# A change to a kernel

A Trainium2 kernel in raw Bass. Each change is traced through the code before it is run; then its result is given, and at the end why.

## The inputs

From the reference program:

~~~python
D_MODEL = 1024
BATCH = 1
SEQ = 128
DEPTH = 2
DEC_BATCH = 1
DEC_SEQ = 512
PAST_LEN = 128
GRID_W = 64
N_HEADS = 16
N_KV_HEADS = 4
HEAD_DIM = D_MODEL // N_HEADS
AXIS_DIM = HEAD_DIM // 2
ROPE_THETA = 10000.0
Q_BLOCK = 128
N_ATTN_LAYERS = (DEPTH + 1) // 2
N_CONV_LAYERS = DEPTH // 2
CONV_W = 3
PEER_HEADS = 8
N_KEYS = 128
N_EXPERTS = N_KEYS * N_KEYS
D_KEY = 256
D_KEY_HALF = D_KEY // 2
PEER_TOPK = 16
TOK_BLOCK = 128
N_MOD = 6
EPS = 1e-6
kernel_name = "hybrid_dit_gqa_shortconv_peer_step"
_drawn_inputs = setup_inputs
def setup_inputs(seed: int = 0) -> dict:
    key = jax.random.key(seed)
    ks = jax.random.split(key, 24)
    f32 = jnp.float32
    D = D_MODEL
    nrm = lambda k, shape, s: jax.random.normal(k, shape, f32) * s
    qkv_cols = (N_HEADS + 2 * N_KV_HEADS) * HEAD_DIM
    return {
        "x_prompt": nrm(ks[0], (BATCH, SEQ, D), 1.0),
        "x_sample": nrm(ks[1], (DEC_BATCH, DEC_SEQ, D), 1.0),
        "cache_k": nrm(ks[2], (DEC_BATCH, N_ATTN_LAYERS, PAST_LEN, N_KV_HEADS, HEAD_DIM), 1.0),
        "cache_v": nrm(ks[3], (DEC_BATCH, N_ATTN_LAYERS, PAST_LEN, N_KV_HEADS, HEAD_DIM), 1.0),
        "c": nrm(ks[4], (DEC_BATCH, D), 1.0),
        "c_ctx": nrm(ks[5], (D,), 1.0),
        "w_ada": nrm(ks[6], (DEPTH, D, N_MOD * D), 0.5 * D ** -0.5),
        "b_ada": nrm(ks[7], (DEPTH, N_MOD * D), 0.02),
        "norm_mix": 1.0 + nrm(ks[8], (DEPTH, D), 0.02),
        "norm_ffn": 1.0 + nrm(ks[9], (DEPTH, D), 0.02),
        "norm_final": 1.0 + nrm(ks[10], (D,), 0.02),
        "w_qkv": nrm(ks[11], (N_ATTN_LAYERS, D, qkv_cols), D ** -0.5),
        "q_gain": 1.0 + nrm(ks[12], (N_ATTN_LAYERS, HEAD_DIM), 0.02),
        "k_gain": 1.0 + nrm(ks[13], (N_ATTN_LAYERS, HEAD_DIM), 0.02),
        "w_o": nrm(ks[14], (N_ATTN_LAYERS, N_HEADS * HEAD_DIM, D), (N_HEADS * HEAD_DIM) ** -0.5),
        "w_bcx": nrm(ks[15], (N_CONV_LAYERS, D, 3 * D), D ** -0.5),
        "conv_w": nrm(ks[16], (N_CONV_LAYERS, CONV_W, D), CONV_W ** -0.5),
        "conv_b": nrm(ks[17], (N_CONV_LAYERS, D), 0.02),
        "w_conv_out": nrm(ks[18], (N_CONV_LAYERS, D, D), D ** -0.5),
        "w_pq": nrm(ks[19], (DEPTH, D, PEER_HEADS * D_KEY), D ** -0.5),
        "sub_keys": nrm(ks[20], (DEPTH, PEER_HEADS, 2, N_KEYS, D_KEY_HALF), D_KEY_HALF ** -0.5),
        "u_exp": nrm(ks[21], (DEPTH, N_EXPERTS, D), D ** -0.5),
        "v_exp": nrm(ks[22], (DEPTH, N_EXPERTS, D), PEER_HEADS ** -0.5),
    }
def setup_inputs(seed=0):
    import zlib
    import numpy as np
    out = dict(_drawn_inputs(seed))
    spreads = {}
    factors = {'cache_k': 5.233,
     'cache_v': 4.45,
     'norm_mix': 2.99,
     'norm_ffn': 4.348,
     'norm_final': 8.329,
     'q_gain': 8.0,
     'k_gain': 2.833,
     'conv_b': 27.588}
    for name, (base, spread) in spreads.items():
        noise = np.random.default_rng([zlib.crc32(name.encode()), seed]).standard_normal(out[name].shape)
        drawn = base * np.exp(spread * noise) if base else spread * noise
        out[name] = __import__('jax').numpy.asarray(drawn.astype(out[name].dtype))
    for name, factor in factors.items():
        out[name] = (out[name] * factor).astype(out[name].dtype)
    return out
~~~

## The kernel

This version passes the check below. Parts that the changes do not touch are left out, as marked.

~~~python
import math
import numpy as np
import concourse.bass as bass
from concourse import mybir
P = 128
ALU = mybir.AluOpType
ACT = mybir.ActivationFunctionType
F32 = mybir.dt.float32
F32R = mybir.dt.float32r
U32 = mybir.dt.uint32
AX_X = mybir.AxisListType.X
D = 1024
DJ = D // P
NS = 512
NP = 128
NT = NS + NP
TT = NT // P
DEPTH = 2
HEADS, KVH, HD = 16, 4, 64
GRID_W = 64
PH, NKEY, TOPK = 8, 128, 16
HC = PH * 2
PICKS = PH * TOPK
EPS = 1e-6
LOWEST = -3.0e38
RAW = 4
# ... lines 27 to 32 stand in the diff
          ("bcx", N_BCX), ("co", N_CO), ("pq1", N_PQ), ("dense1", 2 * NB_E)]
RAW_AT, SPLIT_AT, PROJ_AT = {}, {}, {}
_raw = _split = _proj = 0
# ... lines 36 to 40 left out
RING = 4
PAIRS = DEPTH * N_ADA // 2
PAIR_0 = N_FIRST // 2
QKV_PAIR = {k: (PAIR_0 + k - 2,) for k in range(2, N_QKV)}
WO_PAIR = {k: (PAIR_0 + 10 + 2 * k, PAIR_0 + 11 + 2 * k) for k in range(7)}
# ... lines 46 to 71 stand in the diff
    def sb(name, shape, dt, at=None):
        size = int(np.prod(shape[1:])) * 4
        if at is None:
            at = off[0]
            off[0] += size
        return nc.alloc_sbuf_tensor_at(name, shape, dt, offset=at), at
    X, at_X = sb("X", [P, DJ, NT], F32)
    H, at_H = sb("H", [P, DJ, NT], F32)
    HH, at_HH = sb("HH", [P, DJ, NT], F32R)
    HL, _ = sb("HL", [P, DJ, NT], F32R)
    BIG, at_BIG = sb("BIG", [P, HC, NT], F32)
    RW, _ = sb("RW", [P, RAW, DJ, P], F32)
    SH, _ = sb("SH", [P, 2, DJ, P], F32R)
    SL, _ = sb("SL", [P, 2, DJ, P], F32R)
    SK, at_SK = sb("SK", [P, HC, NKEY], F32)
    CO, _ = sb("CO", [P, C_ALL], F32)
    CAND, at_CAND = sb("CAND", [P, PH, TOPK, TOPK], F32)
    WK, at_WK = sb("WK", [P, HC, NKEY], F32)
    HTOK, at_HTOK = sb("HTOK", [P, D], F32)
    ACC, _ = sb("ACC", [P, D], F32)
    small, _ = sb("small", [P, 768], F32)
    at_small = [off[0] - 3072]
    def tiny(name, n, dt=F32, shape=None):
        t, _ = sb(name, shape or [P, n], dt, at=at_small[0])
# ... lines 96 to 98 left out
    M = tiny("M", 192, shape=[P, DEPTH, N_ADA, 2])
    GS = tiny("GS", 64, shape=[P, DEPTH, 2, DJ, 2])
# ... lines 101 to 112 left out
    V16, _ = sb("V16", [P, HC, TOPK], F32)
    I16, _ = sb("I16", [P, HC, TOPK], U32)
    TS, _ = sb("TS", [P, PH, TOPK], F32)
    PO, _ = sb("PO", [P, PH, TOPK], U32)
# ... lines 117 to 126 stand in the diff
    QB, _ = sb("QB", [P, 2, NT], F32, at=at_CAND)
    SC, _ = sb("SC", [P, TT, HC, NKEY], F32, at=at_BIG)
    ROWS, _ = sb("ROWS", [P, RING, D], F32, at=at_BIG)
    GT, _ = sb("GT", [P, 2, NKEY, TG], F32, at=at_X)
    OH, _ = sb("OH", [P, 2, 2, 4, P], F32, at=at_H)
# ... lines 132 to 138 stand in the diff
    SQ, _ = sb("SQ", [P, 2, NT], F32, at=at_H)
    RN, _ = sb("RN", [P, 2, NT], F32, at=at_H + 2 * NT * 4)
    TR, _ = sb("TR", [P, 2, NS], F32, at=at_H + 4 * NT * 4)
    PR = [sb(f"PR{k}", [P, 2, NT], F32, at=at_H + at * NT * 4)[0] for k, at in enumerate((1, 5))]
    PT, _ = sb("PT", [P, 2, NT], F32, at=at_H + 3 * NT * 4)
    KC, _ = sb("KC", [P, 2, P], F32, at=at_CAND)
    VC, _ = sb("VC", [P, 2 * P], F32, at=at_CAND + 1024)
    SQR, _ = sb("SQR", [P, 3, NT], F32, at=at_WK)
    HH2, _ = sb("HH2", [P, DJ, NT], F32R, at=at_BIG + DJ * NT * 4)
    HL2, _ = sb("HL2", [P, DJ, NT], F32R, at=at_H)
    GC, _ = sb("GC", [P, NT], F32, at=at_WK)
    UU, _ = sb("UU", [P, NT], F32, at=at_WK + 2560)
    CC, _ = sb("CC", [P, NT], F32, at=at_CAND)
    RR, _ = sb("RR", [P, NT], F32, at=at_CAND + 2560)
    PS = nc.alloc_psum_tensor("PS", [P, 8, 512], F32)
    PSf = PS[:].rearrange("p b n -> p (b n)")
# ... lines 155 to 163 left out
    MEAN, HEADM, SWAP, ID = (CO[:, c:c + P] for c in (C_MEAN, C_HEAD, C_SWAP, C_ID))
    IOTA = CO[:, C_IOTA:C_IOTA + NKEY]
    HTOK_PS = PSf[:, 1024:2048]
    IOTA_PS = PSf[:, 2048:2048 + NKEY]
# ... lines 168 to 173 stand in the diff
    sk_in = sem("sk_in")
    raw_in = [sem(f"raw_in{k}") for k in range(RAW)]
# ... lines 176 to 186 left out
        sem(n) for n in ("hsq_done", "hvar_done", "hrt_done", "hq_done", "hrot_done", "hrope_done"))
    score_done, nb_done, exp_done, p_done, pt_done, ptc_done, pv_done, o_done = (
        sem(n) for n in ("score_done", "nb_done", "exp_done", "p_done", "pt_done",
                         "ptc_done", "pv_done", "o_done"))
# ... lines 191 to 193 left out
    sc_ps, sc_done = sem("sc_ps"), sem("sc_done")
    x_saved, x_back = sem("x_saved"), sem("x_back")
# ... lines 196 to 201 stand in the diff
    a_done, g_done, acc_done, yt_done, peer_done = (
        sem(n) for n in ("a_done", "g_done", "acc_done", "yt_done", "peer_done"))
    y_done, out_done = sem("y_done"), sem("out_done")
    pick_ready, pick_ps, pick_done = sem("pick_ready"), sem("pick_ps"), sem("pick_done")
    oh_eq, oh_ready = sem("oh_eq"), sem("oh_ready")
    gq_done = sem("gq_done")
    gt_done = sem("gt_done")
    gw_done = [sem(f"gw_done{k}") for k in range(2)]
    gb_in = [sem(f"gb_in{k}") for k in range(2)]
    ge_out = [sem(f"ge_out{k}") for k in range(4)]
    gl_in = [sem(f"gl_in{k}") for k in range(4)]
    a_prod = sem("a_prod")
    gelu_done = sem("gelu_done")
    w_done = sem("w_done")
    wh_done = sem("wh_done")
    wl_done = sem("wl_done")
    v_prod = sem("v_prod")
# ... lines 219 to 232 left out
    def _(sp):
# ... lines 234 to 238 left out
        def chunk(c):
# ... lines 240 to 242 left out
            sp.dma_start(RW[:, c % RAW], wstream[at]).then_inc(raw_in[c % RAW], 16)
        def pair(i):
            n = i - PAIR_0
            if n > 1:
                sp.wait_ge(aw_used, n - 1)
            sp.dma_start(AW[n % 2][:], wpairs[n]).then_inc(aw_in[n % 2], 16)
        def keys(l):
            sp.wait_ge(aw_used, (WO_PAIR[6][1], BCX_PAIR[17][0])[l] + 1 - PAIR_0)
            sp.dma_start(SK[:], subk[l]).then_inc(sk_in, 16)
        for k in range(RAW):
            chunk(k)
        sp.dma_start(CO[:, 0:C_COS], consts[:, 0:C_COS]).then_inc(const_in, 16)
        sp.dma_start(X[:], xT).then_inc(x_in, 16)
        for c in range(RAW, N_FIRST):
            chunk(c)
        def save_x(l):
            sp.wait_ge(xn_done, (2 * l + 2) * DJ)
            sp.dma_start(x_dram, X[:]).then_inc(x_saved, 16)
        def experts(l):
            r0 = RAW_AT[f"dense{l}"]
            def expert_chunk(r):
                if r < 2 * NB_E:
                    src = u_blocks[l][r] if r < NB_E else v_blocks[l][r - NB_E]
                    sp.wait_ge(raw_used, r0 + r + 1 - RAW)
# ... lines 267 to 280 stand in the diff
                    sp.wait_ge(w_done, l * NB_E + GROUP * (gb - 1))
                sp.dma_start(GB[gb % 2][:], g_dram[:, :, gb * GROUP:(gb + 1) * GROUP].rearrange("g p i t -> p g i t")
                             ).then_inc(gb_in[gb % 2], 16)
            def load_gelu(n):
                if n < NB_E:
# ... lines 286 to 302 stand in the diff
            for n in range(NB_E):
                if n < 2:
# ... lines 305 to 311 left out
                if n == NB_E - 16:
                    sp.dma_start(X[:], x_dram).then_inc(x_back, 16)
        for k in range(N_QKV):
            chunk(RAW_AT["qkv"] + k)
            if k == 3:
                sp.dma_start(CO[:, C_COS:], consts[:, C_COS:]).then_inc(axes_in, 16)
# ... lines 318 to 347 left out
    def _(pool):
        def split_low(name, n):
            s0 = SPLIT_AT[name]
            with pool.Fori(0, n // RAW) as i:
                for k in range(RAW):
                    pool.wait_ge(hi_done, i * RAW + (s0 + k + 1))
                    nc.gpsimd.tensor_tensor(SL[:, k % 2], RW[:, k], SH[:, k % 2].bitcast(F32),
                                            ALU.subtract).then_inc(raw_used, 1)
        def experts(l):
            s0 = SPLIT_AT[f"dense{l}"]
            def low(r):
                if r < 2 * NB_E:
# ... lines 360 to 385 stand in the diff
        for name, n in (("bcx", N_BCX), ("co", N_CO), ("pq1", N_PQ)):
            split_low(name, n)
        experts(1)
    @block.tensor
    def _(pe):
        mm = nc.tensor.matmul
        def modulation(name, first=0, end=N_ADA):
# ... lines 393 to 433 left out
        def pairs_at(table, k):
            first = min(p for t in table.values() for p in t)
# ... lines 436 to 475 left out
        def project(name, first, n, hi=HH, lo=HL, norm=None, pairs={}):
# ... lines 477 to 581 left out
        def project_scores(l, name):
            pe.wait_ge(sk_in, 16 * (l + 1))
            pe.wait_ge(mod_done, 3 + l)
            def scores_of(k):
                par = k % 2
                pe.wait_ge(evac_done, 2 + PROJ_AT[name] + k + 1)
                pe.wait_ge(sc_done, 2 + l * HC + k - 1)
# ... lines 589 to 598 left out
            scores_of(N_PQ - 1)
        def experts(l, name):
            project_scores(l, name)
            for j in range(DJ):
                last = nc.tensor.transpose(PSf[:, 1024 + j * P:1024 + (j + 1) * P], H[:, j, NS:NT], ID)
# ... lines 604 to 609 stand in the diff
                if t > 0:
                    pe.wait_ge(pick_done, l * 4 + t)
                for q, src in enumerate((I12[:, 0], I12[:, 1], G[:].rearrange("p h k -> p (h k)"))):
# ... lines 613 to 619 stand in the diff
                    at = 3072 + par * 512 + q * P
                    last = mm(PSf[:, at:at + P], OH[:, par, 0, q], OH[:, par, 1, q], start=True, stop=True)
                last.then_inc(gq_done, 1)
            def u_product(n):
                pe.wait_ge(raw_used, r0 + n + 1)
# ... lines 625 to 631 stand in the diff
                for k in range(4):
                    pe.wait_ge(raw_used, i * 4 + (r0 + NB_E + k + 1))
                    pe.wait_ge(wl_done, i * 4 + (l * NB_E + k + 1))
                    for dj in range(DJ):
# ... lines 636 to 656 stand in the diff
            for j in range(DJ):
                last = nc.tensor.transpose(PSf[:, 1024 + j * P:1024 + (j + 1) * P], ACC[:, j * P:(j + 1) * P], ID)
            last.then_inc(yt_done, 1)
# ... lines 660 to 669 left out
    def _(act):
        def split_high(name, g, k, s):
            act.wait_ge(raw_in[k], g * 16 + 16)
            act.wait_ge(proj_done, s + 1)
            nc.scalar.copy(SH[:, k % 2], RW[:, k]).then_inc(hi_done, 1)
        def split_chunk(name, k):
            split_high(name, RAW_AT[name] // RAW + k // RAW, k % RAW, PROJ_AT[name] + k)
        def pairs_out(table, k):
            for place, i in enumerate(table.get(k, ())):
# ... lines 679 to 681 left out
                nc.scalar.copy(MR[:, i % 2], PSf[:, at:at + 256]).then_inc(row_copied, 1)
# ... lines 683 to 714 left out
        def norm(n):
            if n < 4:
                act.wait_ge(mod_done, n + 1)
            for j in range(DJ):
# ... lines 719 to 723 left out
                for s, (a, b) in enumerate(((NS, NT), (0, NS))):
                    nc.scalar.activation(H[:, j, a:b], H[:, j, a:b], ACT.Identity,
                                         scale=GS[:, n // 2, f, j, s:s + 1],
# ... lines 727 to 729 left out
        def copy_rows(name, first=0, end=N_ADA):
# ... lines 731 to 778 left out
        def turned(n):
            w = key_tiles(n) * P
            for half in range(2):
                act.wait_ge(pt_done, 2 * n + half + 1)
                nc.scalar.copy(PT[:, half, 0:min(w, NS)],
                               PSf[:, 2048 + half * 512:2048 + half * 512 + min(w, NS)]).then_inc(ptc_done, 1)
# ... lines 785 to 800 left out
        turned(len(UNITS) - 1)
        out_high(len(UNITS) - 1)
        residual("wo", 1, "pq")
        def experts(l, name):
            norm(2 * l + 1)
            def scores_out(k):
                act.wait_ge(sc_ps, l * HC + k + 1)
                at = 2048 + (k % 2) * 1024
                nc.scalar.copy(SC[:, :, k], PSf[:, at:at + NT].rearrange("p (s n) -> p s n", n=NKEY)).then_inc(sc_done, 1)
            for k in range(2, N_PQ):
# ... lines 811 to 813 left out
            for k in range(N_PQ - 3, N_PQ):
                scores_out(k)
            r0, g0 = RAW_AT[f"dense{l}"], RAW_AT[f"dense{l}"] // RAW
            def high(r):
                act.wait_ge(raw_in[r % RAW], 16 * (g0 + r // RAW + 1))
                if r < 2:
                    act.wait_ge(proj_done, 2 + PROJ_AT[name] + N_PQ)
                elif r < NB_E + 2:
                    act.wait_ge(a_prod, l * NB_E + r - 1)
                else:
                    act.wait_ge(v_prod, l * NB_E + r - NB_E - 1)
                nc.scalar.copy(SH[:, r % 2], RW[:, r % RAW]).then_inc(hi_done, 1)
            def gelu(n):
# ... lines 827 to 836 stand in the diff
                    act.wait_ge(gw_done[tg % 2], 16 * (tg // 2))
                out = GT[:, tg % 2, :, (g % 4) * 4:(g % 4) * 4 + 4].rearrange("p i t -> p t i")
# ... lines 839 to 848 stand in the diff
                nc.scalar.activation(G[:], G[:], ACT.Exp).then_inc(sm_out, 1)
            def picks_out(t):
                act.wait_ge(pick_ps, l * 4 + t + 1)
                nc.scalar.copy(PK[:, t % 2].rearrange("p q t -> p (q t)"), PSf[:, 2560:2560 + 3 * P]).then_inc(pick_done, 1)
            def w_high(n):
                if n < NB_E:
# ... lines 855 to 876 stand in the diff
            for n in range(NB_E):
                if n < NB_E - 1:
                    high(NB_E + n + 1)
                w_high(n + 2)
                if n == 0:
                    act.wait_ge(a_done, l + 1)
                    nc.scalar.activation(AA[:], AA[:], ACT.Gelu_apprx_tanh).then_inc(g_done, 1)
        experts(0, "pq")
        act.wait_ge(v_prod, NB_E)
# ... lines 886 to 893 left out
        def conv_high(j):
            act.wait_ge(evac_done, 2 + PROJ_AT["bcx"] + 3 * j + 3)
            nc.scalar.copy(HH2[:, j], BIG[:, j]).then_inc(conv_hi, 1)
# ... lines 897 to 916 left out
    def _(dve):
# ... lines 918 to 927 left out
        def norm(n):
# ... lines 929 to 936 left out
            first = DJ if n in (0, 4) else 2
# ... lines 938 to 948 left out
        def queries_out(l, name):
            for k in range(N_PQ):
                dve.wait_ge(proj_done, PROJ_AT[name] + k + 3)
                if k > 1:
                    dve.wait_ge(sc_ps, l * HC + k - 1)
# ... lines 954 to 956 left out
        def residual_out(name, n):
            with dve.Fori(0, n // RAW) as i:
                for k in range(RAW):
                    dve.wait_ge(proj_done, i * RAW + (PROJ_AT[name] + k + 3))
                    for a, b, s in PIECES:
                        x = X[:, bass.ds(i * RAW + k, 1), a:b].rearrange("p o n -> p (o n)")
                        h = a // (NT // 2)
# ... lines 964 to 998 stand in the diff
            v.tensor_tensor(G[:], TS[:], TS[:, :, 0:1].to_broadcast([P, PH, TOPK]), ALU.subtract).then_inc(sm_in, 1)
# ... lines 1000 to 1017 stand in the diff
            v.reciprocal(Z[:], Z[:])
            dve.drain()
# ... lines 1020 to 1081 stand in the diff
            weight_low(1)
            for n in range(NB_E):
                if n + 2 < NB_E:
                    weight(n + 2)
# ... lines 1086 to 1096 stand in the diff
            dve.wait_ge(v_prod, (l + 1) * NB_E)
            dve.wait_ge(x_back, 16 * (l + 1))
            for dj in range(DJ):
                x = X[:, dj, 0:NS]
                v.scalar_tensor_tensor(x, PS[:, dj], M[:, l, 5 * DJ + dj, 1:2], x, ALU.mult, ALU.add).then_inc(v_acc, 1)
            dve.wait_ge(yt_done, l + 1)
            for j in range(DJ):
                x = X[:, j, NS:NT]
                last = v.scalar_tensor_tensor(x, PSf[:, 1024 + j * P:1024 + (j + 1) * P],
                                              M[:, l, 5 * DJ + j, 0:1], x, ALU.mult, ALU.add)
            last.then_inc(peer_done, 1)
        dve.sem_inc(evac_done, 2)
        dve.sem_inc(row_used, RING)
        dve.sem_inc(gt_done, 2)
        dve.sem_inc(gelu_done, 2)
        dve.sem_inc(sc_done, 2)
        v.memset(CS4[:], 0.0)
        dve.drain()
# ... lines 1115 to 1118 left out
        def head_rope(c):
# ... lines 1120 to 1122 left out
            dve.drain()
            v.tensor_tensor(BIG[:, c, 0:NS], BIG[:, c, 0:NS], TR[:, c % 2], ALU.add).then_inc(hrope_done, 1)
# ... lines 1125 to 1130 left out
        for k in range(N_QKV):
            dve.wait_ge(proj_done, PROJ_AT["qkv"] + k + 3)
            to = k if k < 10 else k + 2
# ... lines 1134 to 1182 left out
        for q in range(N_BCX):
# ... lines 1184 to 1189 left out
            elif part == 1:
# ... lines 1191 to 1196 left out
                dve.drain()
                for a, b in ((0, NS), (NS, NT)):
                    v.scalar_tensor_tensor(CC[:, a:b - 1], UU[:, a + 1:b], CV[:, j, 2:3], CC[:, a:b - 1], ALU.mult, ALU.add)
                dve.drain()
                if j > 0:
                    conv_low(j - 1)
            else:
                v.tensor_tensor(halves(BIG[:, j]), halves(CC[:]), ps, ALU.mult).then_inc(evac_done, 1)
                dve.drain()
# ... lines 1206 to 1214 left out
def _constants():
    c = np.zeros((P, C_ALL), np.float32)
    p = np.arange(P)
    c[:, C_MEAN:C_MEAN + P] = 1.0 / D
    c[:, C_HEAD:C_HEAD + P] = (p[:, None] // HD == p[None, :] // HD) / np.float32(HD)
# ... lines 1220 to 1226 stand in the diff
    t = np.arange(NS)
    place = np.where((p % HD < axis)[:, None], (t // GRID_W)[None, :], (t % GRID_W)[None, :]).astype(np.float32)
    ang = (place * inv[p % 16][:, None]).astype(np.float32)
    c[:, C_COS:C_COS + NS] = np.cos(ang)
    c[:, C_SIN:C_SIN + NS] = np.sin(ang) * np.where(p % 32 < 16, -1.0, 1.0)[:, None]
    return c
def kernel(x_prompt, x_sample, cache_k, cache_v, c, c_ctx, w_ada, b_ada, norm_mix, norm_ffn, norm_final,
# ... lines 1234 to 1251 left out
    ins = {
# ... lines 1253 to 1268 left out
        "u_exp0": a["u_exp"][0], "u_exp1": a["u_exp"][1], "v_exp0": a["v_exp"][0], "v_exp1": a["v_exp"][1],
# ... lines 1270 to 1272 left out
    ap = {n: nc.dram_tensor(n, v.shape, F32, kind="ExternalInput").ap() for n, v in ins.items()}
    op = {n: nc.dram_tensor(n, s, F32, kind="ExternalOutput").ap() for n, s in outs.items()}
# ... lines 1275 to 1282 stand in the diff
    k = r["k_new"].transpose(2, 1, 0).reshape(1, 1, NP, KVH, HD)
    v = r["v_new"].reshape(1, 1, NP, KVH, HD)
    return (np.ascontiguousarray(y[NS:])[None], np.ascontiguousarray(y[:NS])[None],
            np.ascontiguousarray(k), np.ascontiguousarray(v))
~~~

## The check

Each version is built for the chip and then run in the instruction-level simulator with its race detector on. The run must end, and the outputs must be finite and agree with the reference within bounds. A version can fail by a data race, a semaphore race, a deadlock, NaN or inf, wrong values, a read of memory that it has not written, or a refusal by the build. The simulator fills memory that was never written with NaN and refuses most reads of bytes that still belong to an earlier tile.

## Change 1, to the kernel above

~~~diff
--- before.py
+++ after.py
@@ -27,6 +27,13 @@
 NB_E = NKEY
 TG = 16
 GROUP = 8
+NG = 32
+ND = NS - NG
+GQ = P // NG
+PG = PICKS // GQ
+NPICK = PICKS + PG
+NQ = ND // 4
+NTG = ND // TG
 N_ADA, N_QKV, N_WO, N_PQ, N_BCX, N_CO = 48, 12, 8, 16, 24, 8
 N_FIRST = 2 * DJ
 STREAM = [("ada", N_FIRST), ("qkv", N_QKV), ("wo", N_WO), ("pq", N_PQ), ("dense0", 2 * NB_E),
@@ -46,26 +53,23 @@
 BCX_PAIR = {k: (PAIR_0 + 24 + k - 2,) for k in range(2, 18)}
 PAIR_BANK = (7, 6)
 SLOT_TILE = (0, TT - 1, 1, 2, 3)
-OH_BLOCKS = 16
-LEAD, BETWEEN = (20, 20), 12
-SEG = [[LEAD[l] + t * (OH_BLOCKS + BETWEEN) for t in range(TT - 1)] for l in range(DEPTH)]
-OH_AT = [{SEG[l][t] + j: t * OH_BLOCKS + j for t in range(TT - 1) for j in range(OH_BLOCKS)} for l in range(DEPTH)]
-PICKS_AT = [{11: 0, **{SEG[l][t]: t for t in range(1, TT - 1)}} for l in range(DEPTH)]
-EXP_AT = [{9: 0, 19: 1, **{SEG[l][t] - 3: t + 1 for t in range(1, TT - 1)}} for l in range(DEPTH)]
-def _pick_blocks(l):
-    at = []
-    for n in range(SEG[l][0], NB_E):
-        if n in OH_AT[l]:
-            at += [n] * (2 - OH_AT[l][n] % 2)
-        elif n < SEG[l][-1]:
-            at += [n] * int(n + 4 in SEG[l] or n + 3 in SEG[l] or n + 2 in SEG[l] or n + 1 in SEG[l])
-        else:
-            at += [n] * 3
-    return at[:PICKS]
-PICK_AT = [_pick_blocks(l) for l in range(DEPTH)]
-VPICK_AT = sorted(list(range(2, NB_E)) + [NB_E // 2, NB_E // 2 + NB_E // 4])
-C_MEAN, C_HEAD, C_SWAP, C_ID, C_IOTA, C_SEL, C_COS, C_SIN = 0, 128, 256, 384, 512, 640, 648, 1160
-C_ALL = 1672
+ROUTE_STEPS = 26
+ROUTE_SPAN = ((0, 1), (11, 28), (28, 45), (45, 68), (68, 91))
+EXP_AT = {9: 0, 25: 1, 42: 2, 65: 3, 88: 4}
+PICKS_AT = {12: 0, 46: 1, 69: 2, 92: 3}
+def _spread(a, b, k):
+    return [a + (b - a) * i // k for i in range(k)]
+def tile_of(g):
+    return (NG + 4 * g) // P
+def token_of(g):
+    return (NG + 4 * g) % P
+QUAD_BLOCK = _spread(13, 45, (P - NG) // 4) + _spread(47, 70, 32) + _spread(70, 93, 32) + _spread(93, 119, 32)
+QUADS_AT = [[g for g in range(NQ) if QUAD_BLOCK[g] == n] for n in range(NB_E)]
+PICK_AT = (_spread(15, 28, 13) + _spread(28, 45, 20) + _spread(45, 68, 35) + _spread(68, 91, 35)
+           + _spread(91, 127, NPICK - 103))
+VPICK_AT = _spread(2, NB_E, NPICK)
+C_MEAN, C_HEAD, C_SWAP, C_ID, C_IOTA, C_SEL, C_COS, C_SIN = 0, 128, 256, 384, 512, 640, 672, 1184
+C_ALL = 1696
 def hybrid_step(nc, xT, cond, consts, wstream, wpairs, bada, gains, hgain, convp, kcache, vcache, subk,
                 u_exp, v_exp, u_blocks, v_blocks, g_dram, ge_dram, x_dram, yT, k_new, v_new):
     off = [16512]
@@ -117,10 +121,10 @@
     AB, _ = sb("AB", [P, 2, PICKS], U32)
     ABF, _ = sb("ABF", [P, 2, PICKS], F32)
     I12, _ = sb("I12", [P, 2, PICKS], F32)
-    EI, _ = sb("EI", [P, PICKS], U32)
+    EI, _ = sb("EI", [P, NPICK], U32)
     G, _ = sb("G", [P, PH, TOPK], F32)
-    AA, _ = sb("AA", [P, PICKS], F32)
-    WW, _ = sb("WW", [P, PICKS], F32)
+    AA, _ = sb("AA", [P, NPICK], F32)
+    WW, _ = sb("WW", [P, NPICK], F32)
     MR, _ = sb("MR", [P, 2, 2 * P], F32)
     CS4, _ = sb("CS4", [P, DJ, 32], F32)
     AW = [sb(f"AW{k}", [P, 2, DJ, P], F32, at=at)[0] for k, at in enumerate((at_HTOK, at_SK))]
@@ -132,7 +136,7 @@
     PK, _ = sb("PK", [P, 2, 3, P], F32, at=at_H + 8192)
     GE, _ = sb("GE", [P, 4, NS], F32, at=at_H + 8192 + 3072)
     EQ, _ = sb("EQ", [P, PICKS, TOPK], F32, at=at_WK)
-    GB = [sb(f"GB{k}", [P, NS // TG, GROUP, TG], F32, at=at)[0] for k, at in enumerate((at_BIG + 16384, at_HH))]
+    GB = [sb(f"GB{k}", [P, NTG, GROUP, TG], F32, at=at)[0] for k, at in enumerate((at_BIG + 16384, at_HH))]
     GL, _ = sb("GL", [P, 4, NS], F32, at=at_BIG + 32768)
     WH, _ = sb("WH", [P, 4, NS], F32R, at=at_CAND)
     WL, _ = sb("WL", [P, 4, NS], F32R, at=at_WK)
@@ -168,6 +172,7 @@
     J16 = IOTA_PS[:, 0:TOPK]
     IF = PSf[:, 2176:2176 + HC * TOPK].rearrange("p (i k) -> p i k", k=TOPK)
     SEL = CO[:, C_SEL:C_SEL + 2]
+    FOLD = CO[:, C_SEL:C_SEL + NG]
     COS, SIN = CO[:, C_COS:C_COS + NS], CO[:, C_SIN:C_SIN + NS]
     sem = nc.alloc_semaphore
     x_in, small_in, const_in, cache_in = sem("x_in"), sem("small_in"), sem("const_in"), sem("cache_in")
@@ -196,6 +201,9 @@
     ht_ps = sem("ht_ps")
     sm_in, sm_out = sem("sm_in"), sem("sm_out")
     ei_done = sem("ei_done")
+    few_in = sem("few_in")
+    few_ps, few_done = sem("few_ps"), sem("few_done")
+    fold_ready = sem("fold_ready")
     row_in = [sem(f"row_in{k}") for k in range(RING)]
     rows_asked = sem("rows_asked")
     row_used = sem("row_used")
@@ -267,14 +275,14 @@
                     sp.dma_start(RW[:, r % RAW], src).then_inc(raw_in[r % RAW], 16)
             def store_gelu(n):
                 sp.wait_ge(gelu_done, 2 + l * NB_E + n + 1)
-                sp.dma_start(ge_dram[n], GE[:, n % 4]).then_inc(ge_out[n % 4], 16)
+                sp.dma_start(ge_dram[n], GE[:, n % 4, NG:NS]).then_inc(ge_out[n % 4], 16)
             def store_gates(tg):
-                sp.wait_ge(gt_done, 2 + l * (NS // 4) + (tg + 1) * (TG // 4))
+                sp.wait_ge(gt_done, 2 + l * NQ + (tg + 1) * (TG // 4))
                 sp.dma_start(g_dram[tg], GT[:, tg % 2]).then_inc(gw_done[tg % 2], 16)
             def load_gates(gb):
                 if gb == 0:
                     for k in range(2):
-                        sp.wait_ge(gw_done[k], 16 * (NS // TG // 2) * (l + 1))
+                        sp.wait_ge(gw_done[k], 16 * (NTG // 2) * (l + 1))
                 elif gb == 1:
                     sp.wait_ge(a_prod, (l + 1) * NB_E)
                 else:
@@ -286,17 +294,17 @@
                     sp.wait_ge(ge_out[n % 4], 16 * (l * (NB_E // 4) + n // 4 + 1))
                     if n >= 4:
                         sp.wait_ge(wl_done, l * NB_E + n - 3)
-                    sp.dma_start(GL[:, n % 4], ge_dram[n]).then_inc(gl_in[n % 4], 16)
+                    sp.dma_start(GL[:, n % 4, NG:NS], ge_dram[n]).then_inc(gl_in[n % 4], 16)
             for r in range(3):
                 expert_chunk(r)
-            last_oh = SEG[l][-1] + OH_BLOCKS - 1
             for n in range(NB_E):
                 expert_chunk(n + 3)
                 if n >= 2:
                     store_gelu(n - 2)
-                if n - 2 in OH_AT[l] and OH_AT[l][n - 2] % 2 == 1:
-                    store_gates(OH_AT[l][n - 2] // 2)
-                if n == last_oh + 3:
+                for tg in range(NTG):
+                    if QUAD_BLOCK[tg * (TG // 4) + TG // 4 - 1] == n - 2:
+                        store_gates(tg)
+                if n == QUAD_BLOCK[-1] + 3:
                     load_gates(0)
                     for b in range(4):
                         load_gelu(b)
@@ -360,26 +368,28 @@
                     pool.wait_ge(hi_done, s0 + r + 1)
                     nc.gpsimd.tensor_tensor(SL[:, r % 2], RW[:, r % RAW], SH[:, r % 2].bitcast(F32),
                                             ALU.subtract).then_inc(raw_used, 1)
-            def gather(table, first, p):
-                n = l * 2 * PICKS + first + p
+            def gather(table, first, s):
+                n, c = (l * 2 + first) * NPICK + s, (s + PICKS) % NPICK
                 pool.wait_ge(row_used, n + 1)
                 pool.sem_inc(rows_asked)
                 nc.gpsimd.indirect_dma_start(
                     ROWS[:, n % RING], None, table[l],
-                    bass.IndirectOffsetOnAxis(ap=EI[:, p:p + 1], axis=0)).then_inc(row_in[n % RING], 16)
+                    bass.IndirectOffsetOnAxis(ap=EI[:, c:c + 1], axis=0)).then_inc(row_in[n % RING], 16)
             low(0)
             for n in range(NB_E):
                 low(n + 1)
-                if n + 1 == PICK_AT[l][0]:
-                    pool.wait_ge(ei_done, l + 1)
-                for p in range(PICKS):
-                    if PICK_AT[l][p] == n + 1:
-                        gather(u_exp, 0, p)
+                for s in range(NPICK):
+                    if PICK_AT[s] == n + 1:
+                        if s == 0:
+                            pool.wait_ge(few_in, 16 * 2 * GQ * (l + 1))
+                        if s == PG:
+                            pool.wait_ge(ei_done, l + 1)
+                        gather(u_exp, 0, s)
             for n in range(NB_E):
                 low(NB_E + n + 1)
-                for p in range(PICKS):
-                    if VPICK_AT[p] == n + 1:
-                        gather(v_exp, PICKS, p)
+                for s in range(NPICK):
+                    if VPICK_AT[s] == n + 1:
+                        gather(v_exp, 1, s)
         for name, n in (("qkv", N_QKV), ("wo", N_WO), ("pq", N_PQ)):
             split_low(name, n)
         experts(0)
@@ -604,6 +614,11 @@
             pe.wait_ge(sc_done, 2 + l * HC + N_PQ - 1)
             last = mm(IOTA_PS, ID, IOTA, start=True, stop=True)
             last.then_inc(ht_ps, 1)
+            pe.wait_ge(sc_done, 2 + l * HC + N_PQ)
+            for j in range(DJ):
+                few = H[:, j, 0:NG].unsqueeze(1).to_broadcast([P, GQ, NG])
+                last = mm(PSf[:, 3072 + j * P:3072 + (j + 1) * P], few, ID, start=True, stop=True)
+            last.then_inc(few_ps, 1)
             r0 = RAW_AT[f"dense{l}"]
             def picks(t):
                 pe.wait_ge(pick_ready, l * 4 + t + 1)
@@ -613,7 +628,7 @@
                     last = nc.tensor.transpose(PSf[:, 2560 + q * P:2560 + (q + 1) * P], src, ID)
                 last.then_inc(pick_ps, 1)
             def quad(g):
-                n, par = l * (NS // 4) + g, g % 2
+                n, par = l * NQ + g, g % 2
                 pe.wait_ge(oh_ready, n + 1)
                 pe.wait_ge(gt_done, n + 1)
                 for q in range(4):
@@ -625,7 +640,7 @@
                 pe.wait_ge(gelu_done, l * NB_E + n + 1)
                 for j in range(DJ):
                     for q, (w, a) in enumerate(((SH, HH), (SH, HL), (SL, HH))):
-                        last = mm(PS[:, n % 2], w[:, n % 2, j], a[:, j, 0:NS],
+                        last = mm(PS[:, n % 2, NG:NS], w[:, n % 2, j], a[:, j, NG:NS],
                                   start=(j == 0 and q == 0), stop=(j == DJ - 1 and q == 2))
                 last.then_inc(a_prod, 1)
             def v_products(i):
@@ -636,21 +651,25 @@
                         for m, (w, a) in enumerate(((SH, WH), (SH, WL), (SL, WH))):
                             start = isinstance(i, int) and i == 0 and k == 0 and m == 0
                             stop = isinstance(i, int) and i > 0 and k == 3 and m == 2
-                            last = mm(PS[:, dj], w[:, k % 2, dj], a[:, k], start=start, stop=stop)
+                            last = mm(PS[:, dj, NG:NS], w[:, k % 2, dj], a[:, k, NG:NS], start=start, stop=stop)
                     last.then_inc(v_prod, 1)
             for n in range(NB_E):
-                if n in PICKS_AT[l]:
-                    picks(PICKS_AT[l][n])
+                if n in PICKS_AT:
+                    picks(PICKS_AT[n])
                 u_product(n)
-                if n in OH_AT[l]:
-                    quad(2 * OH_AT[l][n])
-                    quad(2 * OH_AT[l][n] + 1)
+                for g in QUADS_AT[n]:
+                    if g == 0:
+                        pe.wait_ge(few_done, l + 1)
+                    quad(g)
             pe.wait_ge(gelu_done, 2 + (l + 1) * NB_E)
-            pe.wait_ge(gt_done, 2 + (l + 1) * (NS // 4))
+            pe.wait_ge(gt_done, 2 + (l + 1) * NQ)
             pe.wait_ge(pick_done, 4 * (l + 1))
             v_products(0)
             with pe.Fori(1, NB_E // 4 - 1) as i:
                 v_products(i)
+            pe.wait_ge(fold_ready, l + 1)
+            for dj in range(DJ):
+                mm(PS[:, dj, 0:NG], HTOK[:, dj * P:(dj + 1) * P], FOLD, start=True, stop=True)
             v_products(NB_E // 4 - 1)
             pe.wait_ge(acc_done, l + 1)
             pe.wait_ge(v_acc, l * DJ + 4)
@@ -827,10 +846,10 @@
                 act.wait_ge(a_prod, l * NB_E + n + 1)
                 if l * NB_E + n >= 4:
                     act.wait_ge(ge_out[n % 4], 16 * (l * (NB_E // 4) + n // 4))
-                nc.scalar.activation(GE[:, n % 4], PS[:, n % 2], ACT.Gelu_apprx_tanh).then_inc(gelu_done, 1)
+                nc.scalar.activation(GE[:, n % 4, NG:NS], PS[:, n % 2, NG:NS], ACT.Gelu_apprx_tanh).then_inc(gelu_done, 1)
             def layout(g):
-                tg = l * (NS // TG) + g // 4
-                act.wait_ge(gq_done, 2 + l * (NS // 4) + g + 1)
+                tg = l * NTG + g // 4
+                act.wait_ge(gq_done, 2 + l * NQ + g + 1)
                 if g == 0:
                     act.wait_ge(x_saved, 16 * (l + 1))
                 if g % 4 == 0 and tg > 1:
@@ -839,10 +858,10 @@
                 at = 3072 + (g % 2) * 512
                 nc.scalar.copy(out, PSf[:, at:at + 512].rearrange("p (t i) -> p t i", t=4)).then_inc(gt_done, 1)
             def gates(g):
-                act.wait_ge(oh_eq, l * (NS // 4) + g + 1)
+                act.wait_ge(oh_eq, l * NQ + g + 1)
                 for q in range(4):
-                    t, oh = (g % 32) * 4 + q, OH[:, g % 2, 1, q]
-                    last = nc.scalar.activation(oh, oh, ACT.Copy, scale=PK[:, (g // 32) % 2, 2, t:t + 1])
+                    t, oh = token_of(g) + q, OH[:, g % 2, 1, q]
+                    last = nc.scalar.activation(oh, oh, ACT.Copy, scale=PK[:, tile_of(g) % 2, 2, t:t + 1])
                 last.then_inc(oh_ready, 1)
             def softmax(slot):
                 act.wait_ge(sm_in, l * TT + slot + 1)
@@ -855,22 +874,31 @@
                     act.wait_ge(w_done, l * NB_E + n + 1)
                     if n >= 4:
                         act.wait_ge(v_prod, l * NB_E + n - 3)
-                    nc.scalar.copy(WH[:, n % 4], GL[:, n % 4]).then_inc(wh_done, 1)
+                    nc.scalar.copy(WH[:, n % 4, NG:NS], GL[:, n % 4, NG:NS]).then_inc(wh_done, 1)
+            def few_tokens():
+                act.wait_ge(pick_ready, l * 4 + 1)
+                g_picks = G[:].rearrange("p h k -> p (h k)")
+                for g in range(GQ):
+                    to, at = slice(g * NG, (g + 1) * NG), slice(g * PG, (g + 1) * PG)
+                    act.dma_start(EI[to, PICKS:NPICK], EI[0:NG, at]).then_inc(few_in, 16)
+                    act.dma_start(WW[to, PICKS:NPICK], g_picks[0:NG, at]).then_inc(few_in, 16)
             high(0)
+            act.wait_ge(few_ps, l + 1)
+            nc.scalar.copy(HTOK[:], PSf[:, 3072:4096]).then_inc(few_done, 1)
             for n in range(NB_E):
                 high(n + 1)
-                if n in PICKS_AT[l]:
-                    picks_out(PICKS_AT[l][n])
+                if n in PICKS_AT:
+                    picks_out(PICKS_AT[n])
+                    if PICKS_AT[n] == 0:
+                        few_tokens()
                 if n > 0:
                     gelu(n - 1)
-                if n - 1 in OH_AT[l]:
-                    layout(2 * OH_AT[l][n - 1])
-                    layout(2 * OH_AT[l][n - 1] + 1)
-                if n in OH_AT[l]:
-                    gates(2 * OH_AT[l][n])
-                    gates(2 * OH_AT[l][n] + 1)
-                if n in EXP_AT[l]:
-                    softmax(EXP_AT[l][n])
+                    for g in QUADS_AT[n - 1]:
+                        layout(g)
+                for g in QUADS_AT[n]:
+                    gates(g)
+                if n in EXP_AT:
+                    softmax(EXP_AT[n])
                 if n >= NB_E - 2:
                     w_high(n - (NB_E - 2))
             gelu(NB_E - 1)
@@ -964,35 +992,46 @@
                         last = v.scalar_tensor_tensor(x, PS[:, 2 * (k % 2) + h, a - h * (NT // 2):b - h * (NT // 2)],
                                                       gate_scalar(i, k, int(name == "co"), s), x, ALU.mult, ALU.add)
                     last.then_inc(evac_done, 1)
-        def top16(vals, idx, src, wk, n):
+        def top16(vals, idx, src, wk, n, at_once):
             for i in range(n):
                 v.max(vals[:, i, 0:8], src(i))
+                if (i + 1) % 8 == 0:
+                    yield
             dve.drain()
             for i in range(n):
                 v.max_index(idx[:, i, 0:8], vals[:, i, 0:8], src(i))
                 v.match_replace(wk(i), vals[:, i, 0:8], src(i), LOWEST)
+                if (i + 1) % at_once == 0:
+                    yield
             dve.drain()
             for i in range(n):
                 v.max(vals[:, i, 8:16], wk(i))
+                if (i + 1) % 8 == 0:
+                    yield
             dve.drain()
             for i in range(n):
                 v.max_index(idx[:, i, 8:16], vals[:, i, 8:16], wk(i))
+                if (i + 1) % 8 == 0:
+                    yield
             dve.drain()
         def route_halves(n):
             slot = n % TT
             dve.wait_ge(sc_done, 2 + (n // TT + 1) * HC)
-            top16(V16, I16, lambda i: SC[:, slot, i], lambda i: SC[:, slot, i], HC)
+            yield from top16(V16, I16, lambda i: SC[:, slot, i], lambda i: SC[:, slot, i], HC, 4)
             v.tensor_copy(IF, I16[:])
             vv = V16[:].rearrange("p (h c) k -> p h c k", c=2)
             v.tensor_tensor(CAND[:], vv[:, :, 0].unsqueeze(3).to_broadcast([P, PH, TOPK, TOPK]),
                             vv[:, :, 1].unsqueeze(2).to_broadcast([P, PH, TOPK, TOPK]), ALU.add)
             dve.drain()
+            yield
         def route(n, picks_before):
             cf = CAND[:].rearrange("p h a b -> p h (a b)")
             wf = WK[:].rearrange("p (h c) n -> p h (c n)", c=2)
-            top16(TS, PO, lambda i: cf[:, i], lambda i: wf[:, i], PH)
+            yield from top16(TS, PO, lambda i: cf[:, i], lambda i: wf[:, i], PH, 2)
             if picks_before:
                 dve.wait_ge(pick_ps, picks_before)
+            if n % TT == 1:
+                dve.wait_ge(few_in, 16 * 2 * GQ * (n // TT + 1))
             po = PO[:].rearrange("p h k -> p (h k)")
             v.tensor_scalar(AB[:, 0], po, 4, None, ALU.logical_shift_right)
             v.tensor_scalar(AB[:, 1], po, 15, None, ALU.bitwise_and)
@@ -1000,18 +1039,24 @@
             dve.drain()
             v.tensor_copy(ABF[:], AB[:])
             dve.drain()
+            yield
             fi = IF.rearrange("p (h c) k -> p h c k", c=2)
             for c in range(2):
                 v.tensor_tensor(EQ[:], ABF[:, c].unsqueeze(2).to_broadcast([P, PICKS, TOPK]),
                                 J16.unsqueeze(1).to_broadcast([P, PICKS, TOPK]), ALU.is_equal)
                 dve.drain()
+                yield
                 e4 = EQ[:].rearrange("p (h k) j -> p h k j", k=TOPK)
                 v.tensor_tensor(e4, e4, fi[:, :, c].unsqueeze(2).to_broadcast([P, PH, TOPK, TOPK]), ALU.mult)
                 dve.drain()
+                yield
                 v.tensor_reduce(I12[:, c], EQ[:], AX_X, ALU.add)
                 dve.drain()
-            if n % TT == 1:
-                v.scalar_tensor_tensor(EI[:], I12[:, 0], float(NKEY), I12[:, 1], ALU.mult, ALU.add).then_inc(ei_done, 1)
+                yield
+            if n % TT < 2:
+                last = v.scalar_tensor_tensor(EI[:, 0:PICKS], I12[:, 0], float(NKEY), I12[:, 1], ALU.mult, ALU.add)
+                if n % TT == 1:
+                    last.then_inc(ei_done, 1)
             dve.wait_ge(sm_out, n + 1)
             v.tensor_reduce(Z[:], G[:], AX_X, ALU.add)
             dve.drain()
@@ -1020,62 +1065,63 @@
             v.tensor_tensor(G[:], G[:], Z[:].unsqueeze(2).to_broadcast([P, PH, TOPK]), ALU.mult)
         def experts(l):
             def one_hots(g):
-                n, par, pk = l * (NS // 4) + g, g % 2, PK[:, (g // 32) % 2]
+                n, par, pk = l * NQ + g, g % 2, PK[:, tile_of(g) % 2]
                 dve.wait_ge(gq_done, n + 1)
-                t = (g % 32) * 4
+                t = token_of(g)
                 shape = [P, 2, 4, P]
                 v.tensor_tensor(OH[:, par], IOTA_PS.unsqueeze(1).unsqueeze(1).to_broadcast(shape),
                                 pk[:, 0:2, t:t + 4].unsqueeze(3).to_broadcast(shape), ALU.is_equal).then_inc(oh_eq, 1)
             def wait_row(n):
                 dve.wait_ge(row_in[n % RING], 16 * (n // RING + 1))
-            def u_pick(p):
-                n = l * 2 * PICKS + p
+            def u_pick(s):
+                n, c = l * 2 * NPICK + s, (s + PICKS) % NPICK
                 wait_row(n)
-                v.tensor_tensor_reduce(ROWS[:, n % RING], ROWS[:, n % RING], HTOK_PS, 1.0, 0.0, ALU.mult, ALU.add,
-                                       AA[:, p:p + 1]).then_inc(row_used, 1)
-            def v_pick(p):
-                n = (l * 2 + 1) * PICKS + p
+                if s == 0:
+                    dve.wait_ge(few_done, l + 1)
+                v.tensor_tensor_reduce(ROWS[:, n % RING], ROWS[:, n % RING], HTOK[:] if s < PG else HTOK_PS,
+                                       1.0, 0.0, ALU.mult, ALU.add, AA[:, c:c + 1]).then_inc(row_used, 1)
+            def v_pick(s):
+                n, c, acc = (l * 2 + 1) * NPICK + s, (s + PICKS) % NPICK, HTOK if s < PG else ACC
                 wait_row(n)
-                v.scalar_tensor_tensor(ACC[:], ROWS[:, n % RING], AA[:, p:p + 1], ACC[:],
+                v.scalar_tensor_tensor(acc[:], ROWS[:, n % RING], AA[:, c:c + 1], acc[:],
                                        ALU.mult, ALU.add).then_inc(row_used, 1)
             def route_slot(slot):
-                route_halves(l * TT + slot)
-                route(l * TT + slot, l * 4 + min(slot, max(slot - 1, 1)))
+                yield from route_halves(l * TT + slot)
+                yield from route(l * TT + slot, l * 4 + min(slot, max(slot - 1, 1)))
                 dve.drain()
                 if slot == 1:
-                    v.tensor_copy(WW[:], G[:].rearrange("p h k -> p (h k)"))
+                    v.tensor_copy(WW[:, 0:PICKS], G[:].rearrange("p h k -> p (h k)"))
                     dve.drain()
                 else:
                     dve.drain().then_inc(pick_ready, 1)
-            def u_picks(blocks):
-                for p in range(PICKS):
-                    if PICK_AT[l][p] in blocks:
-                        u_pick(p)
             dve.wait_ge(ht_ps, l + 1)
-            route_slot(0)
-            route_slot(1)
-            for t in range(TT - 1):
-                if t > 0:
-                    route_slot(t + 1)
-                    u_picks(range(SEG[l][t] - BETWEEN, SEG[l][t]))
-                dve.wait_ge(pick_done, l * 4 + t + 1)
-                for n in range(SEG[l][t], SEG[l][t] + OH_BLOCKS):
-                    one_hots(2 * OH_AT[l][n])
-                    one_hots(2 * OH_AT[l][n] + 1)
-                    u_picks((n,))
-            u_picks(range(SEG[l][-1] + OH_BLOCKS, NB_E))
+            for n in range(NB_E):
+                for slot, (a, b) in enumerate(ROUTE_SPAN):
+                    if n == a:
+                        routing = route_slot(slot)
+                    if a <= n < b:
+                        for step in range(ROUTE_STEPS * (n - a) // (b - a), ROUTE_STEPS * (n - a + 1) // (b - a)):
+                            next(routing, None)
+                for g in QUADS_AT[n]:
+                    if g == 0 or tile_of(g) > tile_of(g - 1):
+                        dve.wait_ge(pick_done, l * 4 + tile_of(g) + 1)
+                    one_hots(g)
+                for s in range(NPICK):
+                    if PICK_AT[s] == n:
+                        u_pick(s)
             dve.drain().then_inc(a_done, 1)
             def weight(n):
                 gb = n // GROUP
                 dve.wait_ge(gl_in[n % 4], 16 * (l * (NB_E // 4) + n // 4 + 1))
                 dve.wait_ge(gb_in[gb % 2], 16 * (l * (NB_E // GROUP // 2) + gb // 2 + 1))
-                w = GL[:, n % 4].rearrange("p (g t) -> p g t", t=TG)
+                w = GL[:, n % 4, NG:NS].rearrange("p (g t) -> p g t", t=TG)
                 v.tensor_tensor(w, w, GB[gb % 2][:, :, n % GROUP], ALU.mult).then_inc(w_done, 1)
             def weight_low(n):
                 dve.wait_ge(wh_done, l * NB_E + n + 1)
                 if n >= 4:
                     dve.wait_ge(v_prod, l * NB_E + n - 3)
-                v.tensor_tensor(WL[:, n % 4], GL[:, n % 4], WH[:, n % 4].bitcast(F32), ALU.subtract).then_inc(wl_done, 1)
+                v.tensor_tensor(WL[:, n % 4, NG:NS], GL[:, n % 4, NG:NS], WH[:, n % 4, NG:NS].bitcast(F32),
+                                ALU.subtract).then_inc(wl_done, 1)
             weight(0)
             weight(1)
             weight_low(0)
@@ -1086,11 +1132,14 @@
                 if n == 1:
                     dve.wait_ge(g_done, l + 1)
                     v.memset(ACC[:], 0.0)
+                    v.memset(HTOK[:], 0.0)
                     v.tensor_tensor(AA[:], AA[:], WW[:], ALU.mult)
-                for p in range(PICKS):
-                    if VPICK_AT[p] == n:
+                for s in range(NPICK):
+                    if VPICK_AT[s] == n:
                         dve.drain()
-                        v_pick(p)
+                        v_pick(s)
+                        if s == PG - 1:
+                            dve.drain().then_inc(fold_ready, 1)
                 if n + 2 < NB_E:
                     weight_low(n + 2)
             dve.drain().then_inc(acc_done, 1)
@@ -1220,7 +1269,7 @@
     c[:, C_SWAP:C_SWAP + P] = p[:, None] == (p[None, :] ^ 16)
     c[:, C_ID:C_ID + P] = np.eye(P)
     c[:, C_IOTA:C_IOTA + NKEY] = np.arange(NKEY)
-    for s in range(2):
+    for s in range(32):
         c[:, C_SEL + s] = p % 32 == s
     axis = HD // 2
     inv = (np.float32(10000.0) ** (-np.arange(0, axis, 2, dtype=np.float32) / np.float32(axis))).astype(np.float32)
@@ -1275,8 +1324,8 @@
     hybrid_step(nc, ap["xT"], ap["cond"], ap["consts"], ap["wstream"], ap["wpairs"], ap["bada"], ap["gains"], ap["hgain"],
                 ap["convp"], ap["kcache"], ap["vcache"], ap["subk"], [ap["u_exp0"], ap["u_exp1"]],
                 [ap["v_exp0"], ap["v_exp1"]], ap["u_blk"], ap["v_blk"],
-                nc.dram_tensor("router_weights", (NS // TG, P, NB_E, TG), F32, kind="Internal").ap(),
-                nc.dram_tensor("gate_acts", (NB_E, P, NS), F32, kind="Internal").ap(),
+                nc.dram_tensor("router_weights", (NTG, P, NB_E, TG), F32, kind="Internal").ap(),
+                nc.dram_tensor("gate_acts", (NB_E, P, ND), F32, kind="Internal").ap(),
                 nc.dram_tensor("x_spill", (P, DJ, NT), F32, kind="Internal").ap(), op["yT"], op["k_new"], op["v_new"])
     r = _run(nc, [ins], core_ids=[0]).results[0]
     y = r["yT"].transpose(2, 1, 0).reshape(NT, D)
~~~

### Trace

1. Hunks in order.
- Constants: `NG = 32`, `ND = 480`, `GQ = 4`, `PG = 32`, `NPICK = 160`, `NQ = 120`, `NTG = 30`. New tables `ROUTE_SPAN`, `EXP_AT`, `PICKS_AT`, `QUAD_BLOCK`, `PICK_AT`, `VPICK_AT`. `C_SEL` grows to 32 columns.
- Buffers: `EI`, `AA`, `WW` become 160 wide, `GB` 30 groups, and `FOLD` is added.
- Semaphores: `few_in`, `few_ps`, `few_done`, `fold_ready`.
- SP: gelu and gate stores and loads cover columns 32:512.
- Pool: `gather` runs over 160 slots. The first 32 wait on `few_in`, the rest on `ei_done`.
- PE: replicating matmuls into banks 6 and 7, products on columns 32:512, and fold matmuls into `PS[:, dj, 0:NG]`.
- ACT: the `HTOK` copy, `few_tokens` DMAs, and quads per block.
- DVE: routing becomes a generator, `HTOK` is used as operand and as accumulator, and `fold_ready` is signalled.
- Host: the selector has 32 columns and the DRAM scratch shapes change.

2. Space. The fixed buffers from 16512 are X, H, HH, HL (81920), BIG 40960, RW 16384, and SH+SL+SK 24576, giving 180352. CO 6784, CAND+WK 16384, HTOK+ACC 8192 and small 3072 give 214784. V16, I16, TS and PO give 217856. AB, ABF and I12 give 220928. EI, G, AA and WW (640+512+640+640) give 223360. MR and CS4 give 226432. 224 KiB is 229376, so the printed allocations leave 2944 bytes. Growth is 480 bytes. Left-out lines may add some; nothing printed overflows.

3. Generator count. Does a routing finish inside its span? `top16` with 16 rows yields 2+4+2+2 = 10, plus 1 after `CAND`, making 11. With 8 rows it yields 1+4+1+1 = 7, making 18. One follows `ABF` (19) and six come from the two-way loop (25). The 26th `next` ends the generator, and `ROUTE_STEPS = 26`. Closed.

4. Deadlock over softmax. Slot 0 runs entirely in DVE block 0 and waits `sm_out`, which ACT gives at n = 9. ACT, PE and Pool blocks 0 to 9 have no DVE wait. Slot 1 writes `G` in its 20th step. 26*(n-10)//17 reaches 20 at block 24, and ACT needs it at 25. Slot 2 reaches it at 41 against 42, slot 3 at 62 against 65, slot 4 at 85 against 88. No cycle appears.

5. Copies of the few tokens. `few_tokens` waits `pick_ready` at l*4+1, which follows a DVE drain after slot 0's `EI` and `G` writes. Eight DMAs give 128 per layer. Slot 1 waits `16 * 2 * GQ * (l + 1)` before overwriting `G` or `EI[:, 0:PICKS]`. The full total is awaited, as the DMA page requires. Closed.

6. The replicating matmuls. Banks 6 and 7 held score k = 15, and `pe.wait_ge(sc_done, 2 + l * HC + N_PQ)` covers its evacuation. The stationary operand is `[P, 4, 32]` with a zero step, 128 columns, with partitions from dim 0. `ID` is fp32 as well. ACT reads after `few_ps`, and quad 0 waits `few_done`. `H` is overwritten by `OH`, `PK` and `GE` only after later PE work. `HTOK` shares bytes with `AW[0]`, whose layer 0 pairs are used before `keys(0)` passes `aw_used` 24, and the PE needs `sk_in`. Closed.

7. Early gathers. Which bytes do they write? `ROWS` is `[P, 4, 1024]` at `at_BIG`, so ring slots 0 to 3 hold bytes 0, 4096, 8192 and 12288 onward. `SC` is `[P, 5, 16, 128]` at the same base, 8192 bytes per slot. Ring slots 0 and 1 cover `SC[:, 0]`. Ring slot 2 covers `SC[:, 1]` rows 0 to 7, and ring slot 3 covers rows 8 to 15. Removed: the wait of the first gather on `ei_done`, which meant slot 1's routing was over.

8. Does the new wait cover `SC[:, 1]`? `few_in` follows `pick_ready` 1, which is only slot 0. Ring slots 0 and 1 are therefore free. For s = 2 the gather waits `row_used` at 3, but `dve.sem_inc(row_used, RING)` already gave 4. For s = 3 it waits 4, also already met.

9. Slot 1 by hand. `PICK_AT` starts 15, 16, 17, 18, so s = 2 is issued in Pool block 16 and s = 3 in Pool block 17. DVE at n = 16 does steps 26*5//17 = 7 to 26*6//17 = 9, meaning the 8th and 9th `next`. The 9th runs `v.max_index(idx[:, i, 8:16], ..., wk(i))` on `SC[:, 1]` rows 0 to 7. At n = 17 the 10th does rows 8 to 15.

10. Could another chain order them? Pool block 16 first does `low(17)`, waiting on ACT's `high(17)`. ACT reaches that after block 15, whose last DVE wait is `oh_eq` for the quad in block 15 (`QUAD_BLOCK` is 13, 14, 15, 17). That proves DVE reached its block 15 one-hots, not the 8th or 9th `next` of block 16. For s = 3, `high(18)` opens ACT block 17 before that block's gates, and block 16 has no quad. Nothing orders the gather's write after these reads. In layer 1, n = 322 needs `row_used` 323 while 324 stand, so the hole repeats. This is an SBUF race between Pool's DMA and DVE.

11. The fold. `v_products(0)` opens each bank with start over columns 32:512, and i = 1 to 30 accumulate. Then `mm(PS[:, dj, 0:NG], HTOK..., FOLD, start=True, stop=True)` runs before `v_products(31)`. The Trainium skill's PSUM page says `first_mm` clears the written bits of the whole 2 KiB bank over the quadrants written, not only its columns. The next matmul, without start, then overwrites columns 32:512, losing blocks 0 to 123. On a chip that gives wrong values for 480 tokens, with no error raised. It comes at the end of a layer.

12. The fold's operands. `HTOK` is cleared after `g_done`, all u picks precede it, and s = 31 raises `fold_ready` on a drain. `FOLD` sums partitions p % 32. DVE does not touch those banks until `v_prod`. Order is sound; only the bits in step 11 are wrong.

13. Weighing. Two faults stand. The gather into ring slots 2 and 3 over `SC[:, 1]` has no ordering edge on any schedule and is met around block 16 of layer 0. The cleared bits spoil the sums later. The forecast is a data race as first failure, with the cleared bits behind it if the race were not reported.

Verdict before the run: it fails with a data race (chance of passing: 3 in 100).

### Result

The version was refused by the build.

~~~text
AssertionError: matmul: the stationary operand (lhsT) lowers to [[5120, 128], [0, 4], [1, 32]], which must be a [K, M] pattern with exactly one free dimension (got 3 dims including the partition dim); slice or rearrange lhsT so its free dims merge (the compiler back end: "RHS AP can only have one free dimension")
  line 1324, in kernel: hybrid_step(nc, ap["xT"], ap["cond"], ap["consts"], ap["wstream"], ap["wpairs"], ap["bada"], ap["gains"], ap["hgain"],
  line 399, in hybrid_step: @block.tensor
  line 682, in _: experts(0, "pq")
  line 620, in experts: last = mm(PSf[:, 3072 + j * P:3072 + (j + 1) * P], few, ID, start=True, stop=True)
~~~

## Trying a fix

Line 620 passes `few` as `lhsT`. `H[:, j, 0:NG].unsqueeze(1).to_broadcast([P, GQ, NG])` lowers to `[[5120, 128], [0, 4], [1, 32]]`: the partitions, a zero-step repeat of 4, and 32 tokens. A stationary operand may have one free dimension, and the steps 0 and 1 cannot merge, so step 6 closed this too soon. A repair must supply a plain 32-column operand and still fill 128 partitions: four matmuls per `j`, one per 32-partition output group, need no staging buffer. No other printed changed matmul repeats its stationary operand. Steps 7 to 11 already found two faults behind it: ring slots 2 and 3 need an edge after slot 1's reads of `SC[:, 1]`, and the fold must not clear its bank.

~~~diff
--- before.py
+++ after.py
@@ -66,5 +66,5 @@
 QUAD_BLOCK = _spread(13, 45, (P - NG) // 4) + _spread(47, 70, 32) + _spread(70, 93, 32) + _spread(93, 119, 32)
 QUADS_AT = [[g for g in range(NQ) if QUAD_BLOCK[g] == n] for n in range(NB_E)]
-PICK_AT = (_spread(15, 28, 13) + _spread(28, 45, 20) + _spread(45, 68, 35) + _spread(68, 91, 35)
+PICK_AT = ([15, 16] + _spread(18, 28, 11) + _spread(28, 45, 20) + _spread(45, 68, 35) + _spread(68, 91, 35)
            + _spread(91, 127, NPICK - 103))
 VPICK_AT = _spread(2, NB_E, NPICK)
@@ -203,4 +203,5 @@
     ei_done = sem("ei_done")
     few_in = sem("few_in")
+    sc_read = sem("sc_read")
     few_ps, few_done = sem("few_ps"), sem("few_done")
     fold_ready = sem("fold_ready")
@@ -383,4 +384,6 @@
                         if s == 0:
                             pool.wait_ge(few_in, 16 * 2 * GQ * (l + 1))
+                        if s == 2:
+                            pool.wait_ge(sc_read, l + 1)
                         if s == PG:
                             pool.wait_ge(ei_done, l + 1)
@@ -617,6 +620,7 @@
             pe.wait_ge(sc_done, 2 + l * HC + N_PQ)
             for j in range(DJ):
-                few = H[:, j, 0:NG].unsqueeze(1).to_broadcast([P, GQ, NG])
-                last = mm(PSf[:, 3072 + j * P:3072 + (j + 1) * P], few, ID, start=True, stop=True)
+                for g in range(GQ):
+                    last = mm(PSf[g * NG:(g + 1) * NG, 3072 + j * P:3072 + (j + 1) * P], H[:, j, 0:NG], ID,
+                              start=True, stop=True)
             last.then_inc(few_ps, 1)
             r0 = RAW_AT[f"dense{l}"]
@@ -670,5 +674,5 @@
             pe.wait_ge(fold_ready, l + 1)
             for dj in range(DJ):
-                mm(PS[:, dj, 0:NG], HTOK[:, dj * P:(dj + 1) * P], FOLD, start=True, stop=True)
+                mm(PS[:, dj, 0:NG], HTOK[:, dj * P:(dj + 1) * P], FOLD, start=False, stop=False)
             v_products(NB_E // 4 - 1)
             pe.wait_ge(acc_done, l + 1)
@@ -1023,5 +1027,7 @@
             v.tensor_tensor(CAND[:], vv[:, :, 0].unsqueeze(3).to_broadcast([P, PH, TOPK, TOPK]),
                             vv[:, :, 1].unsqueeze(2).to_broadcast([P, PH, TOPK, TOPK]), ALU.add)
-            dve.drain()
+            halves_read = dve.drain()
+            if slot == 1:
+                halves_read.then_inc(sc_read, 1)
             yield
         def route(n, picks_before):
~~~

Each stationary operand now has one free dimension. `sc_read` rises in DVE block 18, at the 11th `next`, before that block's `u_pick(2)`; since s = 2 and 3 moved to block 18, the wait closes no cycle, and `PICK_AT` keeps 160 entries. `v_products(0)` left the bits of columns 0:32 clear, so the fold without `start` overwrites there and spares the sums. Remaining risks are fp32 matmuls at output partitions 32, 64 and 96, the fold's flags, and left-out lines; passing looks more likely than not. Chance of passing: 66 in 100.

The patched version passed the check.

The run confirms that the build takes the 32-column operands; the patched version, not run on a chip, passes with all 128 few-token rows still filled. The operand split cures the fault. The `sc_read` wait and the fold's cleared flags passed with it, but no run tested either hunk alone. Given up is part of the early prefetch: gathers s = 2 and 3 now wait for slot 1's halves. The try says that both moved to block 18, but in `PICK_AT` only s = 2 moves, from 17 to 18; s = 3 stood at 18 already. The try is also stricter than the rule where it says that a repair must supply a 32-column operand: a 128-column copy staged in SBUF would have one free dimension too.

## Why change 1 failed

The deciding rule is the compiler back end's, quoted in the message: the stationary operand is a K by M pattern whose free part is one run with one step. The kernel before the change had no few-token matmul. Its printed stationary operands, such as `SH[:, n % 2, j]` and `OH[:, par, 0, q]`, are plain slices that keep to the rule.

On a chip. The build refuses this version, so no program exists and nothing reaches a chip.

The trace in hindsight. Step 6 went wrong: it took a total of 128 columns and a sound partition dim as enough for a stationary operand, and did not test the number of free dims.

Step 4 is one `next` late: `G` is written in the 19th, at blocks 23, 40, 61 and 84. It also says that blocks 0 to 9 have no DVE wait, but `softmax(0)` in ACT block 9 waits on `sm_in`, which DVE raises before it waits on `sm_out`. Its conclusion stands. Step 13 forecast a data race as the first failure, but the build refused the version before any run.

The race of steps 7 to 10 recounts correctly from the printed code, but no run showed it. The patched version orders it with `sc_read`, raised on the drain that ends slot 1's `route_halves` and awaited before s = 2. Slots s = 0 and 1 need no such wait, as step 8 found. Step 11's cleared bits, by the PSUM page, were not shown by a run either. The patched version folds with `start=False` into columns whose bits `v_products(0)` left clear.

To carry over. When a change feeds a broadcast, rearranged or sliced view to a matmul as lhsT, write its step and count pairs and check that the free dims merge into one, before tracing any ordering. A zero-step repeat of more than one, ahead of a run of more than one element, does not merge.
